# A change to a kernel

A Trainium2 kernel in raw Bass. Each change is traced through the code before it is run; then its result is given, and at the end why.

## The inputs

From the reference program:

~~~python
D_MODEL = 1024
BATCH = 1
SEQ = 256
DEPTH = 1
PLE_DIM = 256
D_FF = 2816
FFN_RES_WEIGHT = 0.5
NORM_EPS = 1e-6
Q_BLOCK = 128
MLA_HEADS = 8
MLA_NOPE = 64
MLA_ROPE = 32
MLA_QK = MLA_NOPE + MLA_ROPE
MLA_V = 64
Q_LORA = 384
KV_LORA = 256
ROPE_BASE = 10000.0
SB_HEADS = 8
SB_HEAD_DIM = 64
SB_WIDTH = SB_HEADS * SB_HEAD_DIM
MLA_WIDTH = MLA_HEADS * MLA_V
COL_CQ = Q_LORA
COL_CKV = KV_LORA
COL_KROPE = MLA_ROPE
COL_SB = 3 * SB_WIDTH
COL_GATES = 2 * D_MODEL
IN_COLS = COL_CQ + COL_CKV + COL_KROPE + COL_SB + COL_GATES
SPLITS = list(np.cumsum([COL_CQ, COL_CKV, COL_KROPE, COL_SB])[:])
CHUNK = 64
EPS = 1e-6
N_HEADS = 16
N_KV_HEADS = 4
HEAD_DIM = 64
ROPE_DIM = HEAD_DIM // 4
ROPE_THETA = 500000.0
IDX_HEADS = 8
IDX_DIM = 64
TOPK_MAX = 256
SSD_D_INNER = 2 * D_MODEL
SSD_HEAD_DIM = 64
SSD_HEADS = SSD_D_INNER // SSD_HEAD_DIM
SSD_GROUPS = 4
SSD_STATE = 128
SSD_CONV = 4
SSD_XBC = SSD_D_INNER + 2 * SSD_GROUPS * SSD_STATE
N_EXPERT_GROUPS = 4
EXPERTS_PER_GROUP = 8
def setup_inputs(seed=0):
    out = dict(first_inputs(seed))
    for name, value in second_inputs(seed + 1).items():
        if name != "x":
            out[name + "_2"] = value
    return out
def setup_inputs(seed=0):
    import zlib
    import numpy as np
    out = dict(_drawn_inputs(seed))
    spreads = {}
    factors = {'ffn1_norm': 2.852,
     'mix_norm': 2.894,
     'q_latent_norm': 5.7,
     'kv_latent_norm': 4.305,
     'q_head_norm': 6.384,
     'k_head_norm': 5.091,
     'ffn2_norm': 3.634,
     'ple_norm': 45.32,
     'q_norm_2': 41.453,
     'k_norm_2': 45.699,
     'idx_k_norm_2': 15.123,
     'conv_b_2': 3.037,
     'ssd_norm_2': 26.608,
     'b_route_group_2': 31.72,
     'b_route_expert_2': 32.536,
     'd_skip_2': 2.889,
     'ffn_norm_2': 8.0}
    for name, (base, spread) in spreads.items():
        noise = np.random.default_rng([zlib.crc32(name.encode()), seed]).standard_normal(out[name].shape)
        drawn = base * np.exp(spread * noise) if base else spread * noise
        out[name] = __import__('jax').numpy.asarray(drawn.astype(out[name].dtype))
    for name, factor in factors.items():
        out[name] = (out[name] * factor).astype(out[name].dtype)
    return out
~~~

## The kernel

This version passes the check below. Parts that the changes do not touch are left out, as marked.

~~~python
from contextlib import ExitStack
import numpy as np
import concourse.bass as bass
from concourse import mybir
ALU = mybir.AluOpType
ACT = mybir.ActivationFunctionType
F32 = mybir.dt.float32
F32R = mybir.dt.float32r
I32 = mybir.dt.int32
AX = mybir.AxisListType.X
P = 128
T = 256
NT = T // P
D = 1024
KD = D // P
FF = 2816
NF = FF // 256
# ... lines 18 to 26 left out
NX = (DI + 2 * SG * SN) // P
TAPS = 4
NE, EG, EPG, EH = 32, 4, 8, 256
# ... lines 30 to 44 left out
NSLOT = 3
SLAB = 2048
CONST_AT = {}
def constants():
    j, i = np.arange(P)[:, None], np.arange(P)[None, :]
    wide = lambda a: np.broadcast_to(np.asarray(a, np.float64), (P, np.size(a)))
    ones, zeros = np.ones((P, P)), np.zeros((P, P))
    s = np.arange(T)[None, :]
    half = HD // 4 // 2
# ... lines 54 to 72 left out
    at = 0
# ... lines 74 to 78 left out
def two_blocks(nc, a, out):
    with ExitStack() as ctx:
        def sb(name, shape, dt=F32, scope=ctx):
            return scope.enter_context(nc.sbuf_tensor("sb_" + name, shape, dt))
        bank = [ctx.enter_context(nc.psum_tensor(f"bank{i}", [P, 512], F32)) for i in range(8)]
        sems = {}
        norms = ("n1", "n2", "n3", "n4", "n5", "n6")
        ffns = (("ffn1", NF), ("ffn2", NF), ("moe", NE))
        heads = ("hq", "hk", "ik", "k2", "q2")
# ... lines 88 to 94 stand in the diff
                  [("head_turn", [(nm + "_turn", 6) for nm in turned])],
                  [("attn_" + k, [(nm + "_" + k, c * n // 2) for nm, n in attn]) for k, c in
                   (("s", 2), ("mx", 4), ("nm", 2), ("exp", 4), ("rs", 2), ("pn", 4), ("pt", 2), ("ptc", 2), ("av", 2),
                    ("ohi", 1), ("olo", 1))],
                  [("merge_" + k, [("mg_" + k, 4), ("m2_" + k, 4)]) for k in ("a", "b", "s", "hi", "lo")],
# ... lines 100 to 118 left out
        def S(name):
            sem = place.get(name, (name, 0))[0]
            if sem not in sems:
                sems[sem] = ctx.enter_context(nc.semaphore(sem))
            return sems[sem]
        def reach(name, count):
            base = place.get(name, (name, 0))[1]
            return S(name), count + base if base else count
        raw = sb("raw", [P, NSLOT, SLAB])
        whi = sb("whi", [P, NSLOT, SLAB], F32R)
        wlo = sb("wlo", [P, NSLOT, SLAB], F32R)
        X = sb("X", [P, NT, D])
        with ExitStack() as pa:
            Uh = sb("Uh", [P, KD, T], F32R, pa)
            Ul = sb("Ul", [P, KD, T], F32R, pa)
        deep_uh = sb("deep_uh", [P, SLAB])
        deep_ul = sb("deep_ul", [P, SLAB])
        xn = sb("xn", [P, NT, D])
# ... lines 137 to 140 left out
        sgh = sb("sgh", [P, 2, 512])
# ... lines 142 to 153 left out
        def const(name, lo=0, hi=None):
            at, n = CONST_AT[name]
            return C[:, at + lo:at + (n if hi is None else hi)]
        ident = const("ident")
        stat_at = {}
        def stat(name, n):
            if name not in stat_at:
                stat_at[name] = sum(v[1] for v in stat_at.values())
                stat_at[name] = (stat_at[name], n)
            at, _ = stat_at[name]
            assert at + n <= 320
            return st[:, at:at + n]
# ... lines 166 to 168 left out
        gain_at, at = {}, 0
# ... lines 170 to 175 left out
        def gcol(name, i):
            return G[:, gain_at[name] + i:gain_at[name] + i + 1]
        pb_list = [("q_head_norm", QK), ("k_head_norm", QK), ("q_norm_2", HD), ("k_norm_2", HD), ("idx_k_norm_2", HD),
                   ("dt_bias_2", SH), ("a_log_2", SH), ("d_skip_2", SH), ("b_route_group_2", EG), ("b_route_expert_2", NE)]
        pb_at, at = {}, 0
# ... lines 181 to 186 left out
        with ExitStack() as p1:
# ... lines 188 to 191 left out
            GT = sb("GT", [P, 16, T], F32, p1)
# ... lines 193 to 199 left out
            OMh = sb("OMh", [P, 4, T], F32R, p1)
            OMl = sb("OMl", [P, 4, T], F32R, p1)
# ... lines 202 to 255 left out
        PP = GT[:, 0:8].rearrange("p (t a) n -> p t (a n)", t=NT)
# ... lines 257 to 260 left out
        slab_of, slabs, loops = {}, [], {}
# ... lines 262 to 274 left out
        for i, (lo, hi) in enumerate([(0, 256), (256, 512), (512, C1_SQ)]):
            slab(f"lat{i}", w[:, :, lo:hi], KD, hi - lo)
        for j, nm in enumerate(("sq", "sk", "sv")):
# ... lines 278 to 297 left out
        for nm, lo, hi in (("k", C2_K, C2_V), ("v", C2_V, C2_IQ), ("iq0", C2_IQ, C2_IQ + 256), ("iq1", C2_IQ + 256, C2_IK)):
# ... lines 299 to 325 left out
        moe = slab_of["moe"] = len(slabs)
        over = moe + 3 * NE
# ... lines 328 to 358 left out
        def part_cols(i):
            kc, ncol = slabs[i][1:] if i not in range_of_loops else (2, SLAB // 2)
            return [slice(lo * ncol, hi * ncol) for lo, hi in parts(kc)]
        pe, act, dve, pool = nc.tensor, nc.scalar, nc.vector, nc.gpsimd
        def load(sp, i, q=None, src=None):
# ... lines 364 to 371 left out
            kc, ncol = (src.shape[1], src.shape[2]) if src is not None else slabs[i][1:]
            src = slabs[i][0] if src is None else src
            for h, (lo, hi) in enumerate(parts(kc)):
# ... lines 375 to 378 left out
                sp.dma_start(dst, src[:, lo:hi]).then_inc(S(f"raw_full{i % NSLOT}{h}"), 16)
        def split_hi(i, q=None):
            off = 0 if q is None else q
            for h, c in enumerate(part_cols(i)):
                if h == 0 and (i >= NSLOT or q is not None):
                    nc.scalar.wait_ge(*reach("slab_used", i - NSLOT + 1 + 3 * off))
                turn = i // NSLOT + 1 if i < over else taken_by_slot[i % NSLOT] + (i - over) // NSLOT + 1
                nc.scalar.wait_ge(*reach(f"raw_full{i % NSLOT}{h}", 16 * turn + 16 * off))
# ... lines 387 to 392 stand in the diff
                nc.vector.wait_ge(*reach("hi_done", 2 * i + h + 1 + 6 * off))
                nc.vector.tensor_tensor(wlo[:, i % NSLOT, c], raw[:, i % NSLOT, c], whi[:, i % NSLOT, c].bitcast(F32),
                                        ALU.subtract).then_inc(S("lo_done"), 1)
        def expert_hi(i, h):
            c = slice(h * H, (h + 1) * H)
            if h == 0:
                act.wait_ge(*reach("slab_used", i - NSLOT + 1))
            act.wait_ge(*arrived(i, h))
            act.activation(whi[:, i % NSLOT, c], buffers[buffer_of[i]][:, c], ACT.Copy).then_inc(S("hi_done"), 1)
        def expert_lo(i, h):
            c = slice(h * H, (h + 1) * H)
            dve.wait_ge(*reach("hi_done", 2 * i + h + 1))
            dve.tensor_tensor(wlo[:, i % NSLOT, c], buffers[buffer_of[i]][:, c], whi[:, i % NSLOT, c].bitcast(F32),
                              ALU.subtract).then_inc(S("lo_done"), 1)
        nxt = {"hi": 0, "lo": 0}
        def hi_upto(name, k=0):
            n = min((slab_of[name] if isinstance(name, str) else name) + k + NSLOT, len(slabs))
            while nxt["hi"] < n:
                i = nxt["hi"]
                if moe <= i < over:
                    expert_hi(i, 0)
                    expert_hi(i, 1)
                else:
                    split_hi(i)
                nxt["hi"] += 1
        def lo_upto(name, k=0):
            n = min((slab_of[name] if isinstance(name, str) else name) + k + NSLOT, len(slabs))
            while nxt["lo"] < n:
                i = nxt["lo"]
                if moe <= i < over:
                    expert_lo(i, 0)
                    expert_lo(i, 1)
                else:
                    split_lo(i)
                nxt["lo"] += 1
        def used(eng, name, k=0):
            eng.wait_ge(*reach("slab_used", slab_of[name] + k + 1))
        owner = [None] * 8
        def claim(b, sem, count):
            if owner[b] is not None:
                pe.wait_ge(*reach(owner[b][0], owner[b][1]))
            owner[b] = (sem, count)
        def mm3(o, lh, ll, rh, rl, start, stop):
            pe.matmul(o, lh, rh, start=start, stop=False, skip_group_check=True)
            pe.matmul(o, lh, rl, start=False, stop=False, skip_group_check=True)
            return pe.matmul(o, ll, rh, start=False, stop=stop, skip_group_check=True)
        def wslab(i, kc, ncol):
            sl = i % NSLOT
            v = lambda w: w[:, sl, 0:kc * ncol].rearrange("p (k n) -> p k n", n=ncol)
            return v(whi), v(wlo)
        fresh = []
# ... lines 444 to 454 left out
        def by_feature(i, b, xh, xl, kc, ncol, k0=0, n0=0, n1=None, start=True, stop=True):
            wh, wl = wslab(i, kc, ncol)
            n1 = ncol // P if n1 is None else n1
# ... lines 458 to 462 left out
        def by_token(i, b, xh, xl, kc, ncol, k0=0, c0=0, c1=None, tiles=range(NT), step=256, start=True):
            wh, wl = wslab(i, kc, ncol)
            c1 = ncol if c1 is None else c1
            for k, n in chunk_order(kc, range(len(tiles)), xh):
                tk = slice(tiles[n] * P, (tiles[n] + 1) * P)
                last = mm3(bank[b][:, n * step:n * step + c1 - c0], xh[:, k0 + k, tk], xl[:, k0 + k, tk], wh[:, k, c0:c1],
                           wl[:, k, c0:c1], start and n == 0 and k == 0, k == kc - 1)
            return last
# ... lines 471 to 485 stand in the diff
            pool.wait_ge(*reach("pool_chain", pool_chain[0]))
            w = ss.shape[1]
            pool.tensor_tensor(r, ss, halves[:, 0:w], ALU.pow).then_inc(S(done), 1)
        pool_chain = [0]
        halves = stat("halves", 32)
        def pool_norm(nm):
# ... lines 492 to 531 stand in the diff
                pe.wait_ge(*reach("lo_done", 2 * (g + 1 + (0 if q is None else 3 * q))))
                pe.wait_ge(*reach(nm + "_h", i + 1))
                wh, wl = wslab(g, 2, 1024)
                for t in range(NT):
                    for half in range(2):
                        for k in range(2):
                            f = slice(k * T + t * P, k * T + (t + 1) * P)
                            c = slice(half * 512, (half + 1) * 512)
                            m = mm3(bank[2 * t + half][:, :], hh_[:, f], hl_[:, f], wh[:, k, c], wl[:, k, c], False, last and k == 1)
# ... lines 541 to 547 stand in the diff
                up(i + 1, b + 2, i)
                down(i, b + 4, i)
            down(n - 1, b + 3 * n - 1, None, True)
        def act_ffn(nm, n):
            b = slab_of[nm]
            def silu(i, used_by):
                act.wait_ge(*reach("slab_used", used_by))
                if not (isinstance(i, int) and i == 0):
                    act.wait_ge(*reach(nm + "_mul", i))
# ... lines 557 to 575 left out
                dve.tensor_tensor(sgh[:, 1], sgh[:, 0], bank[5][:, :], ALU.mult).then_inc(S(nm + "_mul"), 1)
# ... lines 577 to 788 left out
                by_token(i, 4 + j, SUh[:, :, u], SUl[:, :, u], KD, 256, tiles=[0]).then_inc(S("slab_used"), 1)
# ... lines 790 to 931 left out
        def dve_head_scale(nm, buf, H, d, gain, out=None):
# ... lines 933 to 1003 left out
        def act_attention(nm, H, scale, outh):
            nmx, sm = stat("att_1", 32), stat("att_2", 32)
            for i in range(H + 5):
                if i < H:
                    act.wait_ge(*reach(nm + "_nm", i + 1))
                    for t, (lo, hi) in enumerate(((0, P), (P, 3 * P))):
                        act.activation(aw[:, i % 3, lo:hi], aw[:, i % 3, lo:hi], ACT.Exp, bias=nmx[:, 2 * i + t:2 * i + t + 1],
                                       scale=scale, accum_out=sm[:, 2 * i + t:2 * i + t + 1]).then_inc(S(nm + "_exp"), 1)
# ... lines 1012 to 1017 left out
                h = i - 4
# ... lines 1019 to 1024 stand in the diff
            return (2, 3, 5, 6)[j] if j < 4 else 7
# ... lines 1026 to 1029 left out
        def rt(name, n):
            if name not in rt_at:
                rt_at[name] = sum(v[1] for v in rt_at.values()), n
            at, _ = rt_at[name]
# ... lines 1034 to 1075 left out
        def _(sp):
# ... lines 1077 to 1096 left out
            for part in range(4):
# ... lines 1098 to 1100 left out
                sp.dma_start(out[0, t * P:(t + 1) * P, c], X[:, t, c]).then_inc(S("out"), 16)
            sp.wait_ge(*reach("out", 64))
        @block.scalar
        def _(_e):
            act.preload_act_table(ACT.Silu)
            act.dma_start(C[:, 0:P], a["const"][:, 0:P]).then_inc(S("ld_ident"), 16)
            for name, n in gain_rows:
                at = gain_at[name]
# ... lines 1109 to 1122 stand in the diff
                          allow_slow_non_contiguous=True).then_inc(S("ld_pos"), 16)
            for name, n in pb_list:
                at = pb_at[name][0]
                act.dma_start(PB[:, at:at + n], a[name][0].partition_broadcast(P)).then_inc(S("ld_pb"), 16)
            act.wait_ge(*reach("angles", 2))
# ... lines 1128 to 1134 stand in the diff
                n = slabs[slab_of[f"lat{i}"]][2]
                act.activation(CQ[:, :, i * 256:i * 256 + n], bank[i].rearrange("p (t n) -> p t n", t=NT)[:, :, 0:n],
                               ACT.Copy).then_inc(S("lat_ev"), 1)
            act.preload_act_table_set("natural_log_exp_and_others")
            act.wait_ge(*reach("lat_ev", 3))
            for t in range(NT):
                act.activation(xn[:, t, 0:QL], CQ[:, t, 0:QL], ACT.Square, accum_out=stat("lat", 4)[:, t:t + 1]).then_inc(S("lat_ss"), 1)
                act.activation(xn[:, t, QL:QL + KVL], CQ[:, t, QL:QL + KVL], ACT.Square,
                               accum_out=stat("lat", 4)[:, 2 + t:3 + t]).then_inc(S("lat_ss"), 1)
            for j, (nm, dst) in enumerate((("sq", sqT), ("sk", skT))):
                for i in range(2):
                    hi_upto(f"{nm}{i}")
                    used(act, f"{nm}{i}")
                    act.activation(dst[:, 2 * i:2 * i + 2].rearrange("p c n -> p (c n)"), bank[3 + 2 * j + i][:, :], ACT.Copy,
                                   scale=0.125 if nm == "sq" else 1.0).then_inc(S("sqk_ev"), 1)
# ... lines 1150 to 1211 left out
            for q in range(4):
                act.activation(GT[:, 4 * q:4 * q + 4].rearrange("p c n -> p (c n)"), GT[:, 4 * q:4 * q + 4].rearrange("p c n -> p (c n)"),
                               ACT.Sigmoid).then_inc(S("gsig"), 1)
            for q in range(4):
                hi_upto(f"sbr{q // 2}")
                act.wait_ge(*reach("mg_s", q + 1))
# ... lines 1218 to 1240 stand in the diff
            outs += [("k", 4, K2[:].rearrange("p t h d -> p t (h d)"), 256), ("v", 5, V2[:], 256),
                     ("iq0", 6, IQ[:, :, 0:4].rearrange("p t h d -> p t (h d)"), 256),
                     ("iq1", 7, IQ[:, :, 4:8].rearrange("p t h d -> p t (h d)"), 256),
                     ("ik_dt", 0, IKW[:], HD + IH), ("ik_dt", 0, ssm[:, 0:2], SH)]
            for nm, b, dst, n in outs:
                hi_upto(nm)
                used(act, nm)
                act.activation(dst, tok(b, n, HD + IH if n == SH else 0), ACT.Copy).then_inc(S("b2_ev"), 1)
# ... lines 1249 to 1361 left out
            for c in range(8):
# ... lines 1363 to 1369 left out
                if c % 2:
                    act.wait_ge(*reach("yz", c + 1))
                    for t in range(NT):
                        act.wait_ge(*reach("yg_ss", 2 * (c // 2) + t)) if c > 1 or t else act.wait_ge(*reach("seg_m", 16))
                        act.activation(awf[:, 0:512], XS[:, t, c // 2 * 512:c // 2 * 512 + 512], ACT.Square,
                                       accum_out=stat("yg", 8)[:, 4 * t + c // 2:4 * t + c // 2 + 1]).then_inc(S("yg_ss"), 1)
            gate2_out(6)
            gate2_out(7)
            for j in range(8):
                act.wait_ge(*reach("yt_tr", j + 1))
                for c in range(2):
                    act.activation(YTh[:, 2 * j + c], bank[j % 4][:, c * T:(c + 1) * T], ACT.Copy,
                                   scale=gcol("ssd_norm_2", 2 * j + c)).then_inc(S("yt_hi"), 1)
# ... lines 1383 to 1386 left out
            for q in range(4):
                v = G2[:, 4 * q:4 * q + 4].rearrange("p c n -> p (c n)")
                act.activation(v, v, ACT.Sigmoid).then_inc(S("g2sig"), 1)
            for q in range(4):
# ... lines 1391 to 1398 stand in the diff
            act.preload_act_table(ACT.Exp)
            act.wait_ge(*reach("r_gl", 1))
            act.activation(rt("gexp", 8), rt("gexp", 8), ACT.Exp).then_inc(S("r_e"), 1)
            for c in range(KD):
                act.wait_ge(*reach("su_mm", c + 1))
                act.activation(SUh[:, c].rearrange("p g n -> p (g n)"), bank[su_bank[c]][:, :], ACT.Copy,
                               scale=gcol("ffn_norm_2", c)).then_inc(S("su_hi"), 1)
# ... lines 1406 to 1419 left out
            with act.If(flag != 0):
# ... lines 1421 to 1423 left out
                for c in range(KD):
                    act.wait_ge(*reach("su_mm", KD + c // 4 + 1))
                    act.activation(SUh[:, c, 0], bank[4 + c // 4][:, c % 4 * P:(c % 4 + 1) * P], ACT.Copy,
                                   scale=gcol("ffn_norm_2", c)).then_inc(S("su_hi"), 1)
# ... lines 1428 to 1431 left out
        def _(_e):
            dve.memset(zero[:, :].bitcast(F32), 0.0).then_inc(S("zeroed"), 1)
            n_ld = 16 * (len(gain_rows) + 1)
            for j, (rows, nr, sem) in enumerate(((rows1, n_rows1, "gains"), (rows2, n_rows2, "gains"))):
# ... lines 1436 to 1442 stand in the diff
                chain[0] += 1
# ... lines 1444 to 1446 left out
            posf = stat("posf", NT)
# ... lines 1448 to 1455 left out
            c1 = 6.28125
# ... lines 1457 to 1466 left out
            link(dve.tensor_tensor(r2, r2, rope1[:, 2], ALU.add))
# ... lines 1468 to 1474 stand in the diff
                for k, (lo, hi) in enumerate(((0, QL), (QL, QL + KVL))):
                    dve.tensor_scalar(CQ[:, t, lo:hi], CQ[:, t, lo:hi], stat("lat", 4)[:, 2 * k + t:2 * k + t + 1], None,
                                      ALU.mult).then_inc(S("lat_n"), 1)
            lo_upto("sv1")
            for c in range(5):
                dve.wait_ge(*reach("lt_hi", min(5, c // 2 * 2 + 2)))
                gain = gcol("q_latent_norm", c) if c < 3 else gcol("kv_latent_norm", c - 3)
# ... lines 1482 to 1521 left out
            for q in range(4):
# ... lines 1523 to 1529 left out
                dve.tensor_tensor(sgh[:, q % 2], ga, gb, ALU.add).then_inc(S("mg_s"), 1)
                dve.wait_ge(*reach("mg_hi", q + 1))
                u = slice(2 * q, 2 * q + 2)
                dve.tensor_tensor(Ul[:, u].rearrange("p c n -> p (c n)"), sgh[:, q % 2], Uh[:, u].rearrange("p c n -> p (c n)").bitcast(F32),
                                  ALU.subtract).then_inc(S("mg_lo"), 1)
# ... lines 1535 to 1560 stand in the diff
            ik4 = IKW[:, :, 0:HD].unsqueeze(2)
            R2 = HD // 4 // 2
# ... lines 1563 to 1733 left out
            for q in range(4):
# ... lines 1735 to 1741 left out
                dve.tensor_tensor(sgh[:, q % 2], ga, gb, ALU.add).then_inc(S("m2_s"), 1)
                dve.wait_ge(*reach("m2_hi", q + 1))
# ... lines 1744 to 1756 stand in the diff
            def rlink(ins):
# ... lines 1758 to 1760 left out
            tk = lambda at, n: bank[0].rearrange("p (t n) -> p t n", t=NT)[:, :, at:at + n]
# ... lines 1762 to 1785 left out
            dve.tensor_scalar(oh, gr, 0.0, None, ALU.is_equal).then_inc(S("oh"), 1)
# ... lines 1787 to 1792 left out
            rlink(dve.scalar_tensor_tensor(key, rt("oh", 8), -FAR, ahead, ALU.mult, ALU.add))
# ... lines 1794 to 1806 left out
                dve.scalar_tensor_tensor(SUl[:, c].rearrange("p g n -> p (g n)"), bank[su_bank[c]][:, :], gcol("ffn_norm_2", c),
                                         SUh[:, c].rearrange("p g n -> p (g n)").bitcast(F32), ALU.mult,
                                         ALU.subtract).then_inc(S("su_lo"), 1)
# ... lines 1810 to 1818 left out
            rlink(dve.tensor_tensor(mine, rt("oh", 8), ahead, ALU.mult))
# ... lines 1820 to 1827 left out
            dve.tensor_copy(OV[:], ov).then_inc(S("over"), 1)
# ... lines 1829 to 1849 left out
                    dve.scalar_tensor_tensor(SUl[:, c, 0], bank[4 + c // 4][:, c % 4 * P:(c % 4 + 1) * P], gcol("ffn_norm_2", c),
                                             SUh[:, c, 0].bitcast(F32), ALU.mult, ALU.subtract).then_inc(S("su_lo"), 1)
# ... lines 1852 to 1855 left out
        def _(_e):
# ... lines 1857 to 1872 left out
                pool.tensor_tensor(aw[:, 2 + i % 2], aw[:, 2 + i % 2], const("earlier"), ALU.mult).then_inc(S("sb_spm"), 1)
# ... lines 1874 to 1903 left out
            pool.wait_ge(*reach("over", 1))
# ... lines 1905 to 1908 left out
        def _(_e):
            pe.wait_ge(*reach("ld_ident", 16))
            pe.wait_ge(*reach("ld_rows", 16 * (len(gain_rows) + 1)))
# ... lines 1912 to 1923 stand in the diff
            for j, nm in enumerate(("sq", "sk")):
                for i in range(2):
                    s_ = need(f"{nm}{i}")
                    claim(3 + 2 * j + i, "sqk_ev", 2 * j + i + 1)
                    by_feature(s_, 3 + 2 * j + i, Uh, Ul, KD, 256).then_inc(S("slab_used"), 1)
# ... lines 1929 to 2013 left out
            for c in range(2):
# ... lines 2015 to 2041 stand in the diff
            def xbc(j):
                s_ = need(f"xbc{j}")
                claim(xbc_bank(j), "xb_ev", 3 * j + 1)
                by_feature(s_, xbc_bank(j), Uh, Ul, KD, 256).then_inc(S("slab_used"), 1)
# ... lines 2046 to 2191 left out
            for q in range(4):
                claim(4 + q, "m2_b", q + 1)
                for k in range(2):
                    if q == 0 and k == 1:
# ... lines 2196 to 2217 stand in the diff
            oh = [rt("oh", 8)[:, EG * t:EG * (t + 1)] for t in range(NT)]
            ahead = const("earlier", 0, P)
# ... lines 2220 to 2281 left out
~~~

## The check

Each version is built for the chip and then run in the instruction-level simulator with its race detector on. The run must end, and the outputs must be finite and agree with the reference within bounds. A version can fail by a data race, a semaphore race, a deadlock, NaN or inf, wrong values, a read of memory that it has not written, or a refusal by the build. The simulator fills memory that was never written with NaN and refuses most reads of bytes that still belong to an earlier tile.

## Change 1, to the kernel above

~~~diff
--- before.py
+++ after.py
@@ -88,7 +88,8 @@
         turned = ("hq", "hk", "iq", "ik", "k2", "q2")
         attn = (("mla", MH), ("dsa", H2))
         shared = [[("norm_" + k, [(nm + "_" + k, c) for nm in norms]) for k, c in
-                   (("ss", NT), ("tr", KD // 2), ("hi", KD), ("r", NT), ("xn", NT), ("lo", KD))],
+                   (("ss", NT), ("tr", KD // 2), ("hi", NT * KD), ("r", NT), ("xn", NT), ("lo", NT * KD))],
+                  [("tile", [("t_x2", 1), ("pp_mm", 3), ("t_x4", 1), ("t_x5", 1)])],
                   [("ffn_" + k, [(nm + "_" + k, n) for nm, n in ffns]) for k in ("silu", "mul", "h", "hh")],
                   [("ffn_x", [("ffn1_x", 4), ("ffn2_x", 4)]), ("ffn_acc", [("ffn1_acc", 3), ("ffn2_acc", 3)])],
                   [("head_" + k, [(nm + "_" + k, c) for nm in heads]) for k, c in (("sq", NT), ("red", NT), ("r", 1), ("scaled", 2))],
@@ -387,6 +388,14 @@
                 if h == 0 and i not in range_of_loops and isinstance(slabs[i][0], tuple):
                     nc.scalar.wait_ge(*reach(f"raw_full{i % NSLOT}1", 16 * (i // NSLOT + 1)))
                 nc.scalar.activation(whi[:, i % NSLOT, c], raw[:, i % NSLOT, c], ACT.Copy).then_inc(S("hi_done"), 1)
+        def half_lo(i, h):
+            if moe <= i < over:
+                expert_lo(i, h)
+            else:
+                c = part_cols(i)[h]
+                nc.vector.wait_ge(*reach("hi_done", 2 * i + h + 1))
+                nc.vector.tensor_tensor(wlo[:, i % NSLOT, c], raw[:, i % NSLOT, c], whi[:, i % NSLOT, c].bitcast(F32),
+                                        ALU.subtract).then_inc(S("lo_done"), 1)
         def split_lo(i, q=None):
             off = 0 if q is None else q
             for h, c in enumerate(part_cols(i)):
@@ -471,15 +480,89 @@
         def need(name):
             pe.wait_ge(*reach("lo_done", 2 * slab_of[name] + 2))
             return slab_of[name]
-        def act_norm(nm, ready, gain):
-            for t in range(NT):
-                act.wait_ge(*reach(ready[0], ready[1 + t]))
-                act.activation(xn[:, t], X[:, t], ACT.Square, accum_out=stat("norm", 4)[:, t:t + 1]).then_inc(S(nm + "_ss"), 1)
-            for j in range(KD // 2):
-                act.wait_ge(*reach(nm + "_tr", j + 1))
-                for c in range(2):
-                    act.activation(Uh[:, 2 * j + c], bank[4 + j][:, c * T:(c + 1) * T], ACT.Copy,
-                                   scale=gcol(gain, 2 * j + c)).then_inc(S(nm + "_hi"), 1)
+        turn_banks = {"n1": (6, 7, 2, 3), "n2": (6, 7, 4, 5), "n3": (6, 7, 0, 1), "n4": (6, 7, 2, 3), "n5": (6, 7, 4, 5),
+                      "n6": (4, 5, 6, 7)}
+        def turn_out(nm, t, c):
+            return bank[turn_banks[nm][2 * t + c % 2]][:, c // 2 * P:(c // 2 + 1) * P]
+        def tile_cols(t):
+            return slice(t * P, (t + 1) * P)
+        def act_square(nm, t, ready=None):
+            if ready is not None:
+                act.wait_ge(*reach(*ready))
+            act.activation(xn[:, t], X[:, t], ACT.Square, accum_out=stat("norm", 4)[:, t:t + 1]).then_inc(S(nm + "_ss"), 1)
+        def act_turned(nm, t, gain, chunks=range(KD)):
+            for c in chunks:
+                act.wait_ge(*reach(nm + "_tr", 2 * t + c % 2 + 1))
+                if c >= 2:
+                    act.wait_ge(*reach(nm + "_lo", KD * t + c - 1))
+                act.activation(Uh[:, c, tile_cols(t)], turn_out(nm, t, c), ACT.Copy, scale=gcol(gain, c)).then_inc(S(nm + "_hi"), 1)
+        def dve_scaled(nm, t):
+            dve.wait_ge(*reach(nm + "_r", t + 1))
+            dve.tensor_scalar(xn[:, t], X[:, t], stat("norm", 4)[:, 2 + t:3 + t], None, ALU.mult).then_inc(S(nm + "_xn"), 1)
+        def dve_turned(nm, t, gain, chunks=range(KD)):
+            for c in chunks:
+                dve.wait_ge(*reach(nm + "_hi", KD * t + c + 1))
+                dve.scalar_tensor_tensor(Ul[:, c, tile_cols(t)], turn_out(nm, t, c), gcol(gain, c),
+                                         Uh[:, c, tile_cols(t)].bitcast(F32), ALU.mult, ALU.subtract).then_inc(S(nm + "_lo"), 1)
+        def pe_turn(nm, t):
+            pe.wait_ge(*reach(nm + "_xn", t + 1))
+            for odd in range(2):
+                claim(turn_banks[nm][2 * t + odd], nm + "_lo", KD * t + KD - 1 + odd)
+                for c in range(odd, KD, 2):
+                    last = pe.transpose(turn_out(nm, t, c), xn[:, t, c * P:(c + 1) * P], ident)
+                last.then_inc(S(nm + "_tr"), 1)
+        def feature_tile(i, b, t, xh, xl, nm=None, at_chunk=None):
+            wh, wl = wslab(i, KD, 256)
+            for k in range(KD):
+                if at_chunk is not None and k == at_chunk[0]:
+                    at_chunk[1]()
+                if k in (0, KD // 2):
+                    pe.wait_ge(*reach("lo_done", 2 * i + (2 if k else 1)))
+                if nm is not None:
+                    pe.wait_ge(*reach(nm + "_lo", KD * t + k + 1))
+                for n in range(2):
+                    f = slice(n * P, (n + 1) * P)
+                    last = mm3(bank[b][:, n * T + t * P:n * T + (t + 1) * P], wh[:, k, f], wl[:, k, f], xh[:, k, tile_cols(t)],
+                               xl[:, k, tile_cols(t)], t + k + n == 0, k == KD - 1)
+            return last
+        def token_tile(i, b, t, xh, xl, kc, ncol, at=0, c0=0, c1=None, start=True, made=None, at_chunk=None):
+            wh, wl = wslab(i, kc, ncol)
+            c1 = ncol if c1 is None else c1
+            for k in range(kc):
+                if at_chunk is not None and k == at_chunk[0]:
+                    at_chunk[1]()
+                if k in (0, (kc + 1) // 2):
+                    pe.wait_ge(*reach("lo_done", 2 * i + (2 if k else 1)))
+                if made is not None:
+                    pe.wait_ge(*reach(made[0], made[1] + k // made[2] + 1))
+                last = mm3(bank[b][:, at:at + c1 - c0], xh[:, k, tile_cols(t)], xl[:, k, tile_cols(t)], wh[:, k, c0:c1],
+                           wl[:, k, c0:c1], start and k == 0, k == kc - 1)
+            return last
+        def tokens_by_pairs(names, banks, done, made, tile_done, in_last):
+            for j in range(2):
+                s0, s1 = slab_of[names[2 * j]], slab_of[names[2 * j + 1]]
+                b = banks[2 * j:2 * j + 2]
+                for t in range(NT):
+                    claim(b[t], done, 2 * j + t + 1)
+                if j == 0:
+                    for t in range(NT):
+                        last = token_tile(s0, b[t], t, Uh, Ul, KD, 256, made=made(t))
+                    last.then_inc(S("slab_used"), 1)
+                    for t in range(NT):
+                        last = token_tile(s1, b[t], t, Uh, Ul, KD, 256, at=256, start=False)
+                    last.then_inc(S("slab_used"), 1)
+                else:
+                    token_tile(s0, b[0], 0, Uh, Ul, KD, 256)
+                    token_tile(s1, b[0], 0, Uh, Ul, KD, 256, at=256, start=False).then_inc(S(tile_done), 1)
+                    token_tile(s0, b[1], 1, Uh, Ul, KD, 256).then_inc(S("slab_used"), 1)
+                    token_tile(s1, b[1], 1, Uh, Ul, KD, 256, at=256, start=False, at_chunk=in_last).then_inc(S("slab_used"), 1)
+        def pair_done(eng, names, tile_done, n):
+            if n < 2:
+                used(eng, names[1])
+            elif n == 2:
+                eng.wait_ge(*reach(tile_done, 1))
+            else:
+                used(eng, names[3])
         def pool_rsqrt(r, ss, n, done):
             pool.tensor_scalar(ss, ss, 1.0 / n, EPS, ALU.mult, ALU.add).then_inc(S("pool_chain"), 1)
             pool_chain[0] += 1
@@ -492,40 +575,23 @@
             for t in range(NT):
                 pool.wait_ge(*reach(nm + "_ss", t + 1))
                 pool_rsqrt(stat("norm", 4)[:, 2 + t:3 + t], stat("norm", 4)[:, t:t + 1], D, nm + "_r")
-        def dve_norm(nm, gain):
-            for t in range(NT):
-                dve.wait_ge(*reach(nm + "_r", t + 1))
-                dve.tensor_scalar(xn[:, t], X[:, t], stat("norm", 4)[:, 2 + t:3 + t], None, ALU.mult).then_inc(S(nm + "_xn"), 1)
-            for j in range(KD // 2):
-                dve.wait_ge(*reach(nm + "_hi", 2 * j + 2))
-                for c in range(2):
-                    dve.scalar_tensor_tensor(Ul[:, 2 * j + c], bank[4 + j][:, c * T:(c + 1) * T], gcol(gain, 2 * j + c),
-                                             Uh[:, 2 * j + c].bitcast(F32), ALU.mult, ALU.subtract).then_inc(S(nm + "_lo"), 1)
-        def pe_norm(nm):
-            for t in range(NT):
-                pe.wait_ge(*reach(nm + "_xn", t + 1))
-                for j in range(KD // 2):
-                    if t == 0:
-                        claim(4 + j, nm + "_lo", 2 * j + 2)
-                    for c in range(2):
-                        last = pe.transpose(bank[4 + j][:, c * T + t * P:c * T + (t + 1) * P],
-                                            xn[:, t, (2 * j + c) * P:(2 * j + c + 1) * P], ident)
-                    if t == NT - 1:
-                        last.then_inc(S(nm + "_tr"), 1)
-            fresh.append((nm + "_lo", 1, Uh))
-        def pe_ffn(nm, n):
+        def pe_ffn(nm, n, norm):
             b = slab_of[nm]
+            claim(4, nm + "_silu", n)
+            claim(5, nm + "_mul", n)
+            feature_tile(b, 4, 0, Uh, Ul, norm)
+            feature_tile(b + 1, 5, 0, Uh, Ul, None, (5, lambda: pe_turn(norm, 1)))
+            feature_tile(b, 4, 1, Uh, Ul, norm).then_inc(S("slab_used"), 1)
+            feature_tile(b + 1, 5, 1, Uh, Ul).then_inc(S("slab_used"), 1)
+            pe.wait_ge(*reach("zeroed", 1))
             for k in range(4):
                 claim(k, nm + "_x", k + 1)
                 pe.matmul(bank[k][:, :], zero[:, 0:P], zero[:, :], start=True, stop=False, skip_group_check=True)
-            claim(4, nm + "_silu", n)
-            claim(5, nm + "_mul", n)
             def up(i, g, q=None):
                 off = 0 if q is None else 3 * q
                 for j, done in enumerate(("_silu", "_mul")):
                     pe.wait_ge(*reach("lo_done", 2 * (g + j + 1 + off)))
-                    if i is not None:
-                        pe.wait_ge(*reach(nm + done, i))
+                    pe.wait_ge(*reach(nm + done, i))
                     by_feature(g + j, 4 + j, Uh, Ul, KD, 256).then_inc(S("slab_used"), 1)
             def down(i, g, q=None, last=False):
                 hh_, hl_ = (hh, hl) if not last else (hh_last, hl_last)
@@ -541,7 +607,6 @@
                         if last and 2 * t + half < 3:
                             m.then_inc(S(nm + "_acc"), 1)
                 m.then_inc(S("slab_used"), 1)
-            up(None, b)
             up(1, b + 2)
             down(0, b + 4)
             with pe.Fori(1, n - 1) as i:
@@ -1019,6 +1084,7 @@
                 if h >= 0 and h % 2 == 1:
                     act.wait_ge(*reach(nm + "_av", h + 1))
                     act.activation(outh[:, h // 2], bank[5 + (h // 2) % 2][:, 0:T], ACT.Copy).then_inc(S(nm + "_ohi"), 1)
+        pp_bank, pg_bank = (4, 5, 0, 1), (4, 5, 0, 1)
         gate2_bank = (7, 4, 7, 0, None, None, 6, 7)
         su_bank = (4, 5, 6, 7, 1, 3, 6, 7)
         def xbc_bank(j):
@@ -1109,14 +1175,14 @@
                 act.dma_start(rows1[at:at + n, :], a[name].rearrange("o (c p) -> (o c) p", p=P)).then_inc(S("ld_rows"), 16)
             act.dma_start(rows2[0:n_rows2, :], a["conv_w_2"].rearrange("o t (c p) -> (o t c) p", p=P)).then_inc(S("ld_rows"), 16)
             for t in range(NT):
-                act.wait_ge(*reach(f"ld_x{t}", 16))
-                act.activation(xn[:, t], X[:, t], ACT.Square, accum_out=stat("norm", 4)[:, t:t + 1]).then_inc(S("n1_ss"), 1)
+                act_square("n1", t, (f"ld_x{t}", 16))
             act.wait_ge(*reach("gains", 2))
-            for j in range(KD // 2):
-                act.wait_ge(*reach("n1_tr", j + 1))
-                for c in range(2):
-                    act.activation(Uh[:, 2 * j + c], bank[4 + j][:, c * T:(c + 1) * T], ACT.Copy,
-                                   scale=gcol("ffn1_norm", 2 * j + c)).then_inc(S("n1_hi"), 1)
+            for t in range(NT):
+                act_turned("n1", t, "ffn1_norm")
+                if t == 0:
+                    split_hi(0)
+                    split_hi(1)
+                    nxt["hi"] = 2
             hi_upto("ffn1")
             act.dma_start(C[:, P:], a["const"][:, P:]).then_inc(S("ld_const"), 16)
             act.dma_start(pos[:], a["positions"].rearrange("o (t p) -> p (o t)", p=P),
@@ -1128,7 +1194,10 @@
             act.activation(SIN1, rope1[:, 4], ACT.Sin).then_inc(S("rope1"), 1)
             act.activation(COS1, rope1[:, 5], ACT.Sin).then_inc(S("rope1"), 1)
             act_ffn("ffn1", NF)
-            act_norm("n2", ("ffn1_x", 2, 4), "mix_norm")
+            for t in range(NT):
+                act_square("n2", t, ("ffn1_x", 2 * t + 2))
+            for t in range(NT):
+                act_turned("n2", t, "mix_norm")
             for i in range(3):
                 hi_upto(f"lat{i}")
                 used(act, f"lat{i}")
@@ -1218,23 +1287,43 @@
                 act.activation(Uh[:, 2 * q:2 * q + 2].rearrange("p c n -> p (c n)"), sgh[:, q % 2], ACT.Copy).then_inc(S("mg_hi"), 1)
             act.wait_ge(*reach("p_tr", 1))
             act.activation(OMh[:, 0:2].rearrange("p c n -> p (c n)"), bank[6][:, :], ACT.Copy).then_inc(S("p_hi"), 1)
+            hi_upto("wout2")
+            act_square("n3", 0, ("x2", 3))
             hi_upto("wout3")
-            act_norm("n3", ("x2", 4, 4), "ffn2_norm")
+            act_turned("n3", 0, "ffn2_norm")
+            act_square("n3", 1, ("x2", 4))
+            act_turned("n3", 1, "ffn2_norm")
             act.preload_act_table(ACT.Silu)
             act_ffn("ffn2", NF)
             act.preload_act_table(ACT.Sigmoid)
-            act_norm("n4", ("ffn2_x", 2, 4), "ple_norm")
-            hi_upto("pproj")
-            used(act, "pproj")
-            for c in range(4):
-                act.activation(PP[:, :, c * 256:(c + 1) * 256], bank[c].rearrange("p (t n) -> p t n", t=NT), ACT.Copy).then_inc(S("pp_ev"), 1)
-            for c in range(4):
-                hi_upto(f"pgate{c}")
-                used(act, f"pgate{c}")
-                if c >= 2:
-                    act.wait_ge(*reach("x4", c - 1))
-                act.activation(sgh[:, c % 2], bank[4 + c][:, :], ACT.Sigmoid).then_inc(S("pg"), 1)
-            act_norm("n5", ("x4", 4, 4), "attn_norm_2")
+            for t in range(NT):
+                act_square("n4", t, ("ffn2_x", 2 * t + 2))
+            for t in range(NT):
+                for half in range(2):
+                    if t + half < 2:
+                        act.wait_ge(*reach("pp_mm", 2 * t + half + 1))
+                    else:
+                        used(act, "pproj")
+                    act.activation(PP[:, t, half * 512:(half + 1) * 512], bank[pp_bank[2 * t + half]][:, :], ACT.Copy).then_inc(S("pp_ev"), 1)
+                act_turned("n4", t, "ple_norm")
+            pgates = [f"pgate{c}" for c in range(4)]
+            def ple_gate(n):
+                pair_done(act, pgates, "t_x4", n)
+                if n >= 2:
+                    act.wait_ge(*reach("x4", n - 1))
+                act.activation(sgh[:, n % 2], bank[pg_bank[n]][:, :], ACT.Sigmoid).then_inc(S("pg"), 1)
+            hi_upto("pgate1")
+            ple_gate(0)
+            ple_gate(1)
+            hi_upto("pgate2")
+            ple_gate(2)
+            act_square("n5", 0, ("x4", 3))
+            hi_upto("pgate3")
+            act_turned("n5", 0, "attn_norm_2", range(0, 4))
+            ple_gate(3)
+            act_turned("n5", 0, "attn_norm_2", range(4, KD))
+            act_square("n5", 1, ("x4", 4))
+            act_turned("n5", 1, "attn_norm_2")
             act.preload_act_table_set("natural_log_exp_and_others")
             tok = lambda b, n, at=0: bank[b].rearrange("p (t n) -> p t n", t=NT)[:, :, at:at + n]
             outs = [(f"q{i}", i, xn[:, :, i * 256:(i + 1) * 256], 256) for i in range(4)]
@@ -1391,8 +1480,12 @@
                 hi_upto(f"ws{q}1")
                 act.wait_ge(*reach("m2_s", q + 1))
                 act.activation(Uh[:, 2 * q:2 * q + 2].rearrange("p c n -> p (c n)"), sgh[:, q % 2], ACT.Copy).then_inc(S("m2_hi"), 1)
+            hi_upto("wo2")
+            act_square("n6", 0, ("x5", 3))
             hi_upto("wo3")
-            act_norm("n6", ("x5", 4, 4), "ffn_norm_2")
+            act_turned("n6", 0, "ffn_norm_2")
+            act_square("n6", 1, ("x5", 4))
+            act_turned("n6", 1, "ffn_norm_2")
             for t in range(NT):
                 act.activation(XNh[:, t], xn[:, t], ACT.Copy).then_inc(S("xn_hi"), 1)
             hi_upto("router")
@@ -1436,7 +1529,13 @@
                 dve.wait_ge(*reach("rows_tr", j + 1))
                 dve.tensor_copy(G[:, j * P:j * P + nr], bank[j][:, 0:nr]).then_inc(S("gains"), 1)
             dve.wait_ge(*reach("gains", 2))
-            dve_norm("n1", "ffn1_norm")
+            dve_scaled("n1", 0)
+            dve_scaled("n1", 1)
+            dve_turned("n1", 0, "ffn1_norm")
+            split_lo(0)
+            split_lo(1)
+            nxt["lo"] = 2
+            dve_turned("n1", 1, "ffn1_norm")
             lo_upto("ffn1")
             chain = [0]
             def link(ins):
@@ -1468,7 +1567,11 @@
             for v in (r, r2):
                 dve.tensor_scalar(v, v, lim, -lim, ALU.min, ALU.max).then_inc(S("angles"), 1)
             dve_ffn("ffn1", NF)
-            dve_norm("n2", "mix_norm")
+            dve_scaled("n2", 0)
+            dve_turned("n2", 0, "mix_norm", range(0, 4))
+            dve_scaled("n2", 1)
+            dve_turned("n2", 0, "mix_norm", range(4, KD))
+            dve_turned("n2", 1, "mix_norm")
             lo_upto("lat2")
             dve.wait_ge(*reach("lat_r", 2))
             for t in range(NT):
@@ -1535,26 +1638,51 @@
             dve.wait_ge(*reach("p_hi", 1))
             dve.tensor_tensor(OMl[:, 0:2].rearrange("p c n -> p (c n)"), bank[6][:, :],
                               OMh[:, 0:2].rearrange("p c n -> p (c n)").bitcast(F32), ALU.subtract).then_inc(S("p_lo"), 1)
-            for i in range(4):
-                lo_upto(f"wout{i}")
-                used(dve, f"wout{i}")
-                xs_ = X[:, :, i * 256:(i + 1) * 256]
-                dve.tensor_tensor(xs_, xs_, bank[i].rearrange("p (t n) -> p t n", t=NT), ALU.add).then_inc(S("x2"), 1)
-            dve.wait_ge(*reach("x2", 4))
-            dve_norm("n3", "ffn2_norm")
+            def x_part(n):
+                return X[:, n % 2, n // 2 * 512:(n // 2 + 1) * 512]
+            def add_pair(names, tile_done, n, done):
+                pair_done(dve, names, tile_done, n)
+                dve.tensor_tensor(x_part(n), x_part(n), bank[n][:, :], ALU.add).then_inc(S(done), 1)
+            def add_and_turn(names, tile_done, done, nm, gain):
+                lo_upto(names[1])
+                add_pair(names, tile_done, 0, done)
+                add_pair(names, tile_done, 1, done)
+                lo_upto(names[2])
+                add_pair(names, tile_done, 2, done)
+                dve_scaled(nm, 0)
+                nxt["lo"] += 1
+                last = nxt["lo"] - 1
+                half_lo(last, 0)
+                dve_turned(nm, 0, gain, range(0, 4))
+                add_pair(names, tile_done, 3, done)
+                dve_turned(nm, 0, gain, range(4, KD))
+                half_lo(last, 1)
+                dve_scaled(nm, 1)
+                dve_turned(nm, 1, gain)
+            add_and_turn([f"wout{i}" for i in range(4)], "t_x2", "x2", "n3", "ffn2_norm")
             dve_ffn("ffn2", NF)
-            dve_norm("n4", "ple_norm")
-            for c in range(4):
-                lo_upto(f"pgate{c}")
-                dve.wait_ge(*reach("pg", c + 1))
-                dve.wait_ge(*reach("pp_ev", c + 1))
-                g3 = sgh[:, c % 2].rearrange("p (t n) -> p t n", t=NT)
-                dve.tensor_tensor(g3, g3, PP[:, :, c * 256:(c + 1) * 256], ALU.mult).then_inc(S("pm"), 1)
-                dve.wait_ge(*reach("pm", c + 1))
-                xs_ = X[:, :, c * 256:(c + 1) * 256]
-                dve.tensor_tensor(xs_, xs_, g3, ALU.add).then_inc(S("x4"), 1)
-            dve.wait_ge(*reach("x4", 4))
-            dve_norm("n5", "attn_norm_2")
+            dve_scaled("n4", 0)
+            dve_scaled("n4", 1)
+            for t in range(NT):
+                dve_turned("n4", t, "ple_norm")
+            def ple_add(n):
+                dve.wait_ge(*reach("pg", n + 1))
+                dve.wait_ge(*reach("pp_ev", 2 * (n % 2) + n // 2 + 1))
+                dve.tensor_tensor(sgh[:, n % 2], sgh[:, n % 2], PP[:, n % 2, n // 2 * 512:(n // 2 + 1) * 512], ALU.mult).then_inc(S("pm"), 1)
+                dve.wait_ge(*reach("pm", n + 1))
+                dve.tensor_tensor(x_part(n), x_part(n), sgh[:, n % 2], ALU.add).then_inc(S("x4"), 1)
+            lo_upto("pgate1")
+            ple_add(0)
+            ple_add(1)
+            lo_upto("pgate2")
+            ple_add(2)
+            dve_scaled("n5", 0)
+            dve_turned("n5", 0, "attn_norm_2", range(0, 4))
+            ple_add(3)
+            dve_turned("n5", 0, "attn_norm_2", range(4, KD))
+            lo_upto("pgate3")
+            dve_scaled("n5", 1)
+            dve_turned("n5", 1, "attn_norm_2")
             lo_upto("ik_dt")
             dve.wait_ge(*reach("b2_ev", 10))
             cos2, sin2 = (const(n).rearrange("p (t d) -> p t d", t=NT) for n in ("cos2", "sin2"))
@@ -1744,13 +1872,7 @@
                 u = slice(2 * q, 2 * q + 2)
                 dve.tensor_tensor(Ul[:, u].rearrange("p c n -> p (c n)"), sgh[:, q % 2], Uh[:, u].rearrange("p c n -> p (c n)").bitcast(F32),
                                   ALU.subtract).then_inc(S("m2_lo"), 1)
-            for i in range(4):
-                lo_upto(f"wo{i}")
-                used(dve, f"wo{i}")
-                xs_ = X[:, :, i * 256:(i + 1) * 256]
-                dve.tensor_tensor(xs_, xs_, bank[i].rearrange("p (t n) -> p t n", t=NT), ALU.add).then_inc(S("x5"), 1)
-            dve.wait_ge(*reach("x5", 4))
-            dve_norm("n6", "ffn_norm_2")
+            add_and_turn([f"wo{i}" for i in range(4)], "t_x5", "x5", "n6", "ffn_norm_2")
             lo_upto("router")
             used(dve, "router")
             n_r = [0]
@@ -1912,12 +2034,15 @@
             for j, (rows, nr) in enumerate(((rows1, n_rows1), (rows2, n_rows2))):
                 claim(j, "gains", j + 1)
                 pe.transpose(bank[j][:, 0:nr], rows[0:nr, :], ident[0:nr, 0:nr]).then_inc(S("rows_tr"), 1)
-            pe_norm("n1")
-            pe.wait_ge(*reach("zeroed", 1))
-            pe_ffn("ffn1", NF)
+            pe_turn("n1", 0)
+            pe_ffn("ffn1", NF, "n1")
             pe.wait_ge(*reach("ld_const", 16))
-            pe_norm("n2")
-            for i in range(3):
+            pe_turn("n2", 0)
+            claim(0, "lat_ev", 1)
+            s_ = slab_of["lat0"]
+            token_tile(s_, 0, 0, Uh, Ul, KD, 256, made=("n2_lo", 0, 1), at_chunk=(6, lambda: pe_turn("n2", 1)))
+            token_tile(s_, 0, 1, Uh, Ul, KD, 256, at=256, start=False, made=("n2_lo", KD, 1)).then_inc(S("slab_used"), 1)
+            for i in range(1, 3):
                 s_ = need(f"lat{i}")
                 claim(i, "lat_ev", i + 1)
                 by_token(s_, i, Uh, Ul, KD, slabs[s_][2]).then_inc(S("slab_used"), 1)
@@ -2015,27 +2140,33 @@
                 for t in range(NT):
                     last = pe.transpose(bank[6][:, c * T + t * P:c * T + (t + 1) * P], aw[:, t, c * P:(c + 1) * P], ident)
             last.then_inc(S("p_tr"), 1)
-            fresh.append(("mg_lo", 2, Uh))
-            for i in range(4):
-                s_ = need(f"wout{i}")
-                claim(i, "x2", i + 1)
-                by_token(s_, i, Uh, Ul, KD, 256).then_inc(S("slab_used"), 1)
-            pe_norm("n3")
-            pe_ffn("ffn2", NF)
-            pe_norm("n4")
+            tokens_by_pairs([f"wout{i}" for i in range(4)], (0, 1, 2, 3), "x2", lambda t: ("mg_lo", 0, 2), "t_x2",
+                            (4, lambda: pe_turn("n3", 0)))
+            pe_ffn("ffn2", NF, "n3")
             pe.wait_ge(*reach("p_lo", 1))
-            s_ = need("pproj")
-            for c in range(4):
-                claim(c, "pp_ev", c + 1)
-                last = by_token(s_, c, OMh, OMl, 2, 1024, c0=c * 256, c1=(c + 1) * 256)
-            last.then_inc(S("slab_used"), 1)
-            for c in range(4):
-                s_ = need(f"pgate{c}")
-                claim(4 + c, "pg", c + 1)
-                by_token(s_, 4 + c, Uh, Ul, KD, 256).then_inc(S("slab_used"), 1)
-            pe_norm("n5")
+            s_ = slab_of["pproj"]
+            for t in range(NT):
+                for half in range(2):
+                    b = pp_bank[2 * t + half]
+                    claim(b, "pp_ev", 2 * t + half + 1)
+                    last = token_tile(s_, b, t, OMh, OMl, 2, 1024, c0=half * 512, c1=(half + 1) * 512)
+                    last.then_inc(S("pp_mm" if t + half < 2 else "slab_used"), 1)
+                pe_turn("n4", t)
+            tokens_by_pairs([f"pgate{c}" for c in range(4)], pg_bank, "pg", lambda t: ("n4_lo", KD * t, 1), "t_x4",
+                            (6, lambda: pe_turn("n5", 0)))
+            for t in range(NT):
+                for i in range(2):
+                    if t == 0:
+                        claim(i, "b2_ev", i + 1)
+                    last = token_tile(slab_of[f"q{i}"], i, t, Uh, Ul, KD, 256, at=256 * t, start=t == 0,
+                                      made=("n5_lo", KD * t, 1) if i == 0 else None,
+                                      at_chunk=(6, lambda: pe_turn("n5", 1)) if (t, i) == (0, 1) else None)
+                    if t:
+                        last.then_inc(S("slab_used"), 1)
             for n, (nm, b) in enumerate((("q0", 0), ("q1", 1), ("q2", 2), ("q3", 3), ("k", 4), ("v", 5), ("iq0", 6), ("iq1", 7),
                                          ("ik_dt", 0))):
+                if n < 2:
+                    continue
                 s_ = need(nm)
                 claim(b, "b2_ev", n + 1 if n < 8 else 10)
                 by_token(s_, b, Uh, Ul, KD, slabs[s_][2]).then_inc(S("slab_used"), 1)
@@ -2196,22 +2327,21 @@
                         pe.wait_ge(*reach("yt_lo", 16))
                     s_ = need(f"ws{q}{k}")
                     by_feature(s_, 4 + q, YTh, YTl, KD, 256, k0=KD * k, start=k == 0, stop=k == 1).then_inc(S("slab_used"), 1)
-            fresh.append(("m2_lo", 2, Uh))
-            for i in range(4):
-                s_ = need(f"wo{i}")
-                claim(i, "x5", i + 1)
-                by_token(s_, i, Uh, Ul, KD, 256).then_inc(S("slab_used"), 1)
+            tokens_by_pairs([f"wo{i}" for i in range(4)], (0, 1, 2, 3), "x5", lambda t: ("m2_lo", 0, 2), "t_x5",
+                            (4, lambda: pe_turn("n6", 0)))
             def idle_turns(n, b):
                 for _ in range(n):
                     pe.matmul(bank[b][:, :], zero[:, 0:P], zero[:, :], start=True, stop=True, skip_group_check=True)
-            pe.wait_ge(*reach("x5", 2))
-            idle_turns(10, 1)
-            pe_norm("n6")
+            need("router")
+            claim(0, "oh", 1)
+            s_ = slab_of["router"]
+            wide = dict(kc=KD, ncol=EG + NE)
+            token_tile(s_, 0, 0, Uh, Ul, made=("n6_lo", 0, 1), **wide)
+            pe.wait_ge(*reach("x5", 4))
+            idle_turns(8, 1)
+            pe_turn("n6", 1)
             idle_turns(3, 1)
-            s_ = need("router")
-            claim(0, "oh", 1)
-            by_token(s_, 0, Uh, Ul, KD, EG + NE).then_inc(S("slab_used"), 1)
-            pe.wait_ge(*reach("x5", 4))
+            token_tile(s_, 0, 1, Uh, Ul, at=256, start=False, made=("n6_lo", KD, 1), **wide).then_inc(S("slab_used"), 1)
             idle_turns(7, 1)
             pe.wait_ge(*reach("oh", 1))
             claim(2, "over", 1)
~~~

### Trace

**Step 1. Hunks in order.**
- Counter table: `norm_hi` and `norm_lo` go from `KD` to `NT * KD` per norm, and a shared `tile` semaphore holds `t_x2`, `pp_mm`, `t_x4`, `t_x5`.
- `half_lo`: one half of a slab's low part.
- Norm helpers are rewritten per token tile over banks in `turn_banks`; `feature_tile`, `token_tile`, `tokens_by_pairs` and `pair_done` are added.
- `pe_ffn` does the first up-projection by tile; `up(None, b)` goes.
- `pp_bank`, `pg_bank` are added.
- ACT: n1 to n6, PLE evacuation and gates reordered; `hi_upto("pproj")` goes.
- DVE: matching reorder, `add_and_turn`, `ple_add`.
- PE: matching reorder; several `fresh.append` lines go.

**Step 2. Counts.** `pe_turn` increments `_tr` twice per tile, 4 in all, equal to `KD // 2`. `act_turned` and `dve_turned` give 8 per tile, 16 = `NT * KD`. `pp_mm` is incremented when `t + half < 2`: (0,0), (0,1), (1,0), which is 3. The other tile names are incremented once each, by PE. The offsets agree.

**Step 3. Do ACT and DVE meet in one turn bank?** Chunk c lies in bank `2 * t + c % 2` of the tuple. ACT at c=2 waits `_lo` ≥ `KD*t + 1`, so chunk 0 is finished by DVE; at c=7 it waits 6, so chunk 5 is finished. DVE at c waits `_hi` `KD*t + c + 1`. ACT therefore works at most on the other parity. PE fills the even bank, increments, then fills the odd one, while ACT reads even chunks only. The Trainium skill keys collisions by bank and quadrant; these accesses stay in different banks. The claims release at 7 for even and 8 for odd, the last chunk of each parity.

**Step 4. Written bits in `feature_tile`.** `start` is `t + k + n == 0`, once per bank. That matmul clears the bank's bits; n=1 and t=1 then find clear bits on their first write, overwrite, and add for later k. In `token_tile` the second half uses `start=False` at columns 256 onward of the same bank, which is likewise clear. Router tile 1 at 256 follows tile 0 in bank 0; the idle turns between them go to bank 1, and the n6 transposes to 6 and 7, so bank 0's bits survive.

**Step 5. n1 and ffn1.** DVE scales both tiles, turns tile 0, then `split_lo(0)`, `split_lo(1)`. ACT turns tile 0 and does `split_hi(0)`, `split_hi(1)`. PE runs slab b tile 0, then slab b+1 tile 0 with `pe_turn(norm, 1)` at chunk 5; the `lo_done` wait of 4 at k=4 is met by `split_lo(1)`, which precedes DVE's tile 1. No cycle. Banks 2 and 3 are claimed with `n1_lo` before the zeroing matmuls reuse them. `slab_used` still rises for b, then b+1.

**Step 6. n2 and lat0.** `token_tile(s_, 0, 0, ..., at_chunk=(6, pe_turn n2 1))` needs `lo_done` for lat0 before tile 1 is turned, while DVE's `lo_upto("lat2")` and ACT's `hi_upto("lat0")` come after tile 1. Is lat0 already split at the end of ffn1? The tails of `act_ffn` and `dve_ffn` are left out. `hi_upto` and `lo_upto` run `NSLOT` slabs ahead, so a call for the last ffn slab would cover lat0 and lat1, but no printed line shows one. This remains open. DVE scales tile 1 after four chunks, before PE needs it.

**Step 7. wout and n3.** DVE's `lo_upto(names[1])` reaches wout3, `names[2]` reaches ffn2's first slab, and `half_lo` takes the second. ACT's `hi_upto("wout2")` and `hi_upto("wout3")` reach the same two; they wait for wout1 and wout2 to be used, which PE signals before `pe_turn("n3", 0)`. `dve_scaled` comes before `half_lo`, so that turn is fed. ACT's c=6 waits for DVE chunk 4, which follows `add_pair(3)`; that needs only PE's completion of wout3. No cycle.

Does ACT overwrite `Uh` while PE reads the merge values? Turned tile 0 columns are written after `n3_tr`, behind the tile 0 matmuls in PE order, and the Trainium skill states that MATMULs complete in program order. The remaining matmuls read tile 1. Tile 1 is written only after `x2` reaches 4, behind wout3's use.

**Step 8. `X` and `xn`.** `act_square("n3", 0, ("x2", 3))`: adds 0 and 2 are tile 0, so count 3 covers both. DVE's scale follows through `n3_r`, a chain through ACT and the pool, so its own adds are visible. Add 3 touches tile 1 only; n3 tile 1 waits for 4.

**Step 9. PLE.** Banks 4, 5, 0, 1 are claimed with `pp_ev` 1 to 4. ACT writes `PP[:, t, half]` in that order; `ple_add(n)` waits `2 * (n % 2) + n // 2 + 1`: 1, 3, 2, 4, correct. Gate n uses bank `pg_bank[n]`, tile n%2, half n//2, matching `tokens_by_pairs`. `sgh` reuse waits `x4` at n−1. pproj must be split before `n4` is turned, again by ffn2's unseen tail. The removed `hi_upto("pproj")` is consistent with its being there already; `lo_upto` was never called for pproj by name. This rests on the same unseen lines.

**Step 10. pgate, n5, q0, q1.** `hi_upto("pgate1")` reaches pgate3 and waits for pgate0's use, which PE gives before any gate result is needed. Next, `hi_upto("pgate3")` waits pgate2's use, signalled before `pe_turn("n5", 0)`. DVE's `ple_add(3)` waits gate 3, which ACT runs after four turned chunks, matching DVE's own split. q1 is split by `lo_upto("pgate3")` before `dve_scaled("n5", 1)`, so q1's chunk 6 turn is fed, provided q0 and q1 follow pgate3; the slab list is left out. Banks 4 and 5 await `pg` 1 and 2.

**Step 11. wo, n6, router.** `names[2]` covers the router and `half_lo` hands the first expert slab to `expert_lo`. `hi_upto("wo3")` precedes the n6 turns. Bank 1 for idle turns is free once `x5` is 4, awaited just before. `need("router")` is met before n6.

**Step 12. Removed waits.** Each removed `fresh` entry has a replacement `made` or `nm` wait on the first consumer; q1 has none but follows q0's waits in the same queue. `zeroed` is now waited inside `pe_ffn` before the zeroing. Operand forms are the old ones at 128 columns; no new buffer is added.

**Step 13. Weighing.** No race, wrong index or cycle closes in the printed lines. The riskiest new access is ACT's write into `Uh` tile 0 beside PE's tile 1 reads, closed by `n3_tr` behind the tile 0 matmuls. The leftover risk is a deadlock if lat0 or pproj is not split by the end of the ffn loops. The forecast is a pass.

Verdict before the run: it passes the check (chance of passing: 75 in 100).

### Result

The version passed the check. It also gave the right result on a Trainium2 chip.

## Why change 1 passed

A near version failed with a data race:

~~~text
PsumBankConflict: PSUM bank conflict (core 0): DVE READ(bank6) and the earlier Activation READ(bank6) both use PSUM bank 6, partitions 0-31, and nothing orders them: the earlier instruction is Activation instruction #18 and engine DVE is only synchronized with Activation instructions through #15.
Prior Instruction I-1095 : ACT Activation wait:S[norm_tr]>=1 out=[dt.float32r@sb_Uh_set+768:[[2048, 128], [1, 128]]] in=[dt.float32@bank6_set+384:[[512, 128], [1, 128]], 0, dt.float32@sb_G_set+3:[[256, 128], [1, 1]], 0] func=ActivationFunctionType.Copy  update:S[norm_hi]++1
[cut]
~~~

From that version to this one (the hunks that bear on the fault; one other is left out):

~~~diff
--- before.py
+++ after.py
@@ -484,5 +484,5 @@
                       "n6": (4, 5, 6, 7)}
         def turn_out(nm, t, c):
-            return bank[turn_banks[nm][2 * t + c // 4]][:, c % 4 * P:(c % 4 + 1) * P]
+            return bank[turn_banks[nm][2 * t + c % 2]][:, c // 2 * P:(c // 2 + 1) * P]
         def tile_cols(t):
             return slice(t * P, (t + 1) * P)
@@ -493,5 +493,7 @@
         def act_turned(nm, t, gain, chunks=range(KD)):
             for c in chunks:
-                act.wait_ge(*reach(nm + "_tr", 2 * t + c // 4 + 1))
+                act.wait_ge(*reach(nm + "_tr", 2 * t + c % 2 + 1))
+                if c >= 2:
+                    act.wait_ge(*reach(nm + "_lo", KD * t + c - 1))
                 act.activation(Uh[:, c, tile_cols(t)], turn_out(nm, t, c), ACT.Copy, scale=gcol(gain, c)).then_inc(S(nm + "_hi"), 1)
         def dve_scaled(nm, t):
@@ -505,10 +507,9 @@
         def pe_turn(nm, t):
             pe.wait_ge(*reach(nm + "_xn", t + 1))
-            for c in range(KD):
-                if c % 4 == 0:
-                    claim(turn_banks[nm][2 * t + c // 4], nm + "_lo", KD * t + c + 4)
-                last = pe.transpose(turn_out(nm, t, c), xn[:, t, c * P:(c + 1) * P], ident)
-                if c % 4 == 3:
-                    last.then_inc(S(nm + "_tr"), 1)
+            for odd in range(2):
+                claim(turn_banks[nm][2 * t + odd], nm + "_lo", KD * t + KD - 1 + odd)
+                for c in range(odd, KD, 2):
+                    last = pe.transpose(turn_out(nm, t, c), xn[:, t, c * P:(c + 1) * P], ident)
+                last.then_inc(S(nm + "_tr"), 1)
         def feature_tile(i, b, t, xh, xl, nm=None, at_chunk=None):
             wh, wl = wslab(i, KD, 256)
~~~

The easiest break was ACT and DVE reading one turn bank together. The replaced `dve_norm` waited `2 * j + 2`, so ACT had finished both chunks of a bank before DVE read it. The new `dve_turned` waits per chunk.

The near version put four chunks in one bank with `c // 4`. Its message shows ACT on chunk 3 (`sb_Uh_set+768`, `bank6_set+384`, wait `S[norm_tr]>=1`) as instruction #18, with DVE ordered only through #15. Counting back, #15 is likely chunk 0, so the DVE read is likely chunk 0's, which waits for `_hi` 1 only. Nothing held ACT back from chunks 1 to 3 in that bank.

Here `c % 2` alternates the banks, and `act.wait_ge(*reach(nm + "_lo", KD * t + c - 1))` makes ACT's chunk c wait until DVE has finished chunk c−2, the previous one in that bank. DVE's `KD * t + c + 1` gives the other direction. `pe_turn` fills the even bank, increments, then fills the odd one, with claims at 7 and 8 for tile 0, 15 and 16 for tile 1.

The rule is in the message and in the Trainium skill's PSUM page, which counts a ScalarE read against a VectorE read of one bank and quadrant as a collision. The near version on a chip: not run.

The trace in hindsight. The forecast was right, and step 3 decided it: the alternating banks and the `_lo` wait are what the near version lacked. Step 13 ranked another access, ACT's write into `Uh`, as riskiest.

Step 12 is false in "Operand forms are the old ones at 128 columns": `token_tile` passes 256 columns for most slabs, `EG + NE` = 36 for the router, and 512 for `pproj`, where the old call had 256. 512 fp32 still fit one bank.

Steps 6, 9 and 10 rested on left-out lines: the tails of `act_ffn` and `dve_ffn`, and the slab list. The pass settles the deadlock doubts over lat0 and `pproj` for this build.

To carry over. When a two-reader PSUM hand-off is cut from whole banks to chunks, check for each chunk that each reader waits for the other reader's last access to that bank, not only for the data to be ready.
